# A change to a kernel

A Trainium2 kernel in Tile. Each change is traced through the code before it is run; then its result is given, and at the end why.

## The inputs

From the reference program:

~~~python
D_MODEL = 1024
BATCH = 1
SEQ = 1024
DEPTH = 1
CHUNK = 64
EPS = 1e-6
N_BRANCH = 2
CONV_DIM = D_MODEL
CONV_WIDTH = 3
SSM_EXPAND = 2
D_SSM = SSM_EXPAND * D_MODEL
SSM_HEAD_DIM = 64
SSM_HEADS = D_SSM // SSM_HEAD_DIM
SSM_GROUPS = 8
SSM_STATE = 128
SSM_CONV_WIDTH = 4
SSM_CONV_DIM = D_SSM + 2 * SSM_GROUPS * SSM_STATE
DT_MIN = 1e-3
DT_MAX = 1e-1
D_FF = 4 * D_MODEL
N_MOD = 6
kernel_name = "hybrid_shortconv_ssd_gated_trunk"
_drawn_inputs = setup_inputs
def setup_inputs(seed: int = 0) -> dict:
    key = jax.random.key(seed)
    ks = jax.random.split(key, 24)
    d_proj = sum(proj_sizes())
    f32 = jnp.float32
    def nrm(k, shape, scale):
        return jax.random.normal(k, shape, f32) * scale
    dt0 = jnp.exp(jax.random.uniform(ks[10], (DEPTH, SSM_HEADS), f32,
                                     np.log(DT_MIN), np.log(DT_MAX)))
    dt_bias = dt0 + jnp.log(-jnp.expm1(-dt0))
    return {
        "x": nrm(ks[0], (BATCH, SEQ, D_MODEL), 1.0),
        "c": nrm(ks[1], (BATCH, D_MODEL), 1.0),
        "w_ada": nrm(ks[2], (DEPTH, D_MODEL, N_MOD * D_MODEL), 0.5 * D_MODEL ** -0.5),
        "b_ada": nrm(ks[3], (DEPTH, N_MOD * D_MODEL), 0.02),
        "ln1": 1.0 + nrm(ks[4], (DEPTH, D_MODEL), 0.1),
        "ln2": 1.0 + nrm(ks[5], (DEPTH, D_MODEL), 0.1),
        "w_in": nrm(ks[6], (DEPTH, D_MODEL, d_proj), D_MODEL ** -0.5),
        "conv_w": nrm(ks[7], (DEPTH, CONV_WIDTH, CONV_DIM), CONV_WIDTH ** -0.5),
        "ssm_conv_w": nrm(ks[8], (DEPTH, SSM_CONV_WIDTH, SSM_CONV_DIM), SSM_CONV_WIDTH ** -0.5),
        "ssm_conv_b": nrm(ks[9], (DEPTH, SSM_CONV_DIM), 0.01),
        "dt_bias": dt_bias,
        "a_log": jnp.log(jax.random.uniform(ks[11], (DEPTH, SSM_HEADS), f32, 1.0, 16.0)),
        "d_skip": 1.0 + nrm(ks[12], (DEPTH, SSM_HEADS), 0.1),
        "ssm_norm_w": 1.0 + nrm(ks[13], (DEPTH, D_SSM), 0.1),
        "w_conv_out": nrm(ks[14], (DEPTH, CONV_DIM, D_MODEL), CONV_DIM ** -0.5),
        "w_ssm_out": nrm(ks[15], (DEPTH, D_SSM, D_MODEL), D_SSM ** -0.5),
        "w_o": nrm(ks[16], (DEPTH, D_MODEL, D_MODEL), D_MODEL ** -0.5),
        "w_up": nrm(ks[17], (DEPTH, D_MODEL, D_FF), D_MODEL ** -0.5),
        "w_down": nrm(ks[18], (DEPTH, D_FF, D_MODEL), D_FF ** -0.5),
        "final_norm": 1.0 + nrm(ks[19], (D_MODEL,), 0.1),
    }
def setup_inputs(seed=0):
    import zlib
    import numpy as np
    out = dict(_drawn_inputs(seed))
    spreads = {}
    factors = {'ssm_conv_b': 8.0, 'd_skip': 7.332, 'ssm_norm_w': 3.407}
    for name, (base, spread) in spreads.items():
        noise = np.random.default_rng([zlib.crc32(name.encode()), seed]).standard_normal(out[name].shape)
        drawn = base * np.exp(spread * noise) if base else spread * noise
        out[name] = __import__('jax').numpy.asarray(drawn.astype(out[name].dtype))
    for name, factor in factors.items():
        out[name] = (out[name] * factor).astype(out[name].dtype)
    return out
~~~

## The kernel

This version passes the check below.

~~~python
import concourse.bass as bass
import concourse.tile as tile
from concourse import mybir
from concourse.masks import make_identity, make_upper_triangular
F32 = mybir.dt.float32
F32R = mybir.dt.float32r
I32 = mybir.dt.int32
AF = mybir.ActivationFunctionType
ALU = mybir.AluOpType
PSUM = bass.MemoryType.PSUM
DRAM = bass.MemoryType.DRAM
P = 128
T = 1024
H = 512
KT = 8
NH = 32
NG = 8
NC_ = 8
EPS = 1e-6
RSQRT_SEED = 0x5F3759DF
PARTS = ((0, 512, (1, 4, 6)), (512, 256, (1, 3, 4, 6)), (768, 256, (2, 5)))
LN1, LN2, FNORM = 0, 8, 16
CONVW = 24
SCW = CONVW + 24
SCB = SCW + 128
SNW = SCB + 32
BADA = SNW + 16
DSK = BADA + 48
NPAR = DSK + 16
def hybrid_trunk(tc, xT, par, hrows, crow, wada1, wada2, win, wdt, wco, wso, wo, wup, wdn, out):
    nc = tc.nc
    pe, act, dve, pool, sp = nc.tensor, nc.scalar, nc.vector, nc.gpsimd, nc.sync
    def tt(o, a, b, op, eng=dve):
        return eng.tensor_tensor(out=o, in0=a, in1=b, op=op)
    def stt(o, a, s, b, op0, op1):
        return dve.scalar_tensor_tensor(out=o, in0=a, scalar=s, in1=b, op0=op0, op1=op1)
    def tsc(o, a, s1, s2, op0, op1, eng=dve):
        return eng.tensor_scalar(out=o, in0=a, scalar1=s1, scalar2=s2, op0=op0, op1=op1)
    hs = [slice(0, H), slice(H, T)]
    cp = tc.alloc_tile_pool(name="const", bufs=1)
    wp = tc.alloc_tile_pool(name="weights", bufs=4)
    dp = tc.alloc_tile_pool(name="scratch", bufs=1, space=DRAM)
    mm = tc.alloc_tile_pool(name="mm", bufs=4, space=PSUM)
    prm = cp.tile([P, NPAR], F32, name="prm")
    ident = cp.tile([P, P], F32, name="ident")
    tri = cp.tile([P, P], F32, name="tri")
    ones = cp.tile([P, P], F32, name="ones")
    mcol = cp.tile([P, 48], F32, name="mcol")
    s1c = cp.tile([P, 8], F32, name="s1c")
    s2c = cp.tile([P, 8], F32, name="s2c")
    g1c = cp.tile([P, 8], F32, name="g1c")
    gl_d = dp.tile([16, P, T], F32, name="gl_d")
    y_d = dp.tile([16, P, T], F32, name="y_d")
    ac_d = dp.tile([NH, T], F32, name="ac_d")
    ssq_d = dp.tile([NG, T], F32, name="ssq_d")
    rst_d = dp.tile([NG, T], F32, name="rst_d")
    def load_raw(src):
        raw = wp.tile([P, T], F32, name="wraw", bufs=3)
        sp.dma_start(raw, src)
        return raw
    def load_w(src, raw=None):
        if raw is None:
            raw = load_raw(src)
        hi = wp.tile([P, T], F32R, name="whi")
        act.copy(hi, raw)
        lo = wp.tile([P, T], F32R, name="wlo")
        tt(lo, raw, hi.bitcast(F32), ALU.subtract)
        return hi, lo
    def split(hi, lo, src):
        act.copy(hi, src)
        tt(lo, src, hi.bitcast(F32), ALU.subtract)
    def shift_split(hi, lo, src, col):
        act.activation(hi, src, AF.Identity, bias=col)
        stt(lo, src, col, hi.bitcast(F32), ALU.add, ALU.subtract)
    def mm3(outs, wh, wl, xh, xl, start, stop):
        for o, h_, l_ in zip(outs, xh, xl):
            pe.matmul(o, lhsT=wh, rhs=h_, start=start, stop=False)
            pe.matmul(o, lhsT=wh, rhs=l_, start=False, stop=False)
        for o, h_ in zip(outs, xh):
            pe.matmul(o, lhsT=wl, rhs=h_, start=False, stop=stop)
    def proj(w, xh, xl, nk=KT, base=0, halves=(0, 1), width=H):
        wh, wl = w
        ps = [mm.tile([P, H], F32, name="mm")[:, :width] for _ in halves]
        for k in range(nk):
            c0 = base + k * P
            mm3(ps, wh[:, c0:c0 + P], wl[:, c0:c0 + P], [xh[k][h] for h in halves], [xl[k][h] for h in halves],
                k == 0, k == nk - 1)
        return ps
    def rsqrt_eps(tp, src, scale, shape, tag):
        m = tp.tile(shape, F32, name=tag + "m")
        tsc(m, src, scale, EPS, ALU.mult, ALU.add)
        r = tp.tile(shape, F32, name=tag + "r")
        ri = r.bitcast(I32)
        tsc(ri, m.bitcast(I32), -0.5, RSQRT_SEED, ALU.mult, ALU.add)
        t = tp.tile(shape, F32, name=tag + "t")
        for _ in range(3):
            tt(t, r, r, ALU.mult)
            stt(t, t, -0.5, m, ALU.mult, ALU.mult)
            stt(r, t, 1.5, r, ALU.add, ALU.mult)
        return r
    class Stats:
        def __init__(self, tp, pp, eng, nsum, tag=0, width=H):
            self.tp, self.pp, self.eng, self.nsum, self.tag, self.w = tp, pp, eng, nsum, tag, width
            self.n = 0
        def cols(self, sq, first, last):
            if first:
                self.st = self.pp.tile([P, H], F32, name="st")
            for j in range(self.w // P):
                pe.matmul(self.st[:, j:j + 1], lhsT=sq[:, j * P:j * P + P], rhs=ones[:, 0:1],
                          start=first and j == 0, stop=last, skip_group_check=True)
        def add(self, src):
            n, self.n = self.n, self.n + 1
            acc = self.nsum and n == 0
            s_ = self.tp.tile([P, H], F32, name="sacc" if acc else f"ssq{self.tag}", bufs=2)[:, :self.w]
            act.activation(s_, src, AF.Square)
            if acc:
                self.acc = s_
            elif n < self.nsum:
                tt(self.acc, self.acc, s_, ALU.add, eng=self.eng)
                if n == self.nsum - 1:
                    self.cols(self.acc, True, n == 7)
            else:
                self.cols(s_, n == 0, n == 7)
            if n == 7:
                st = self.st
                nb = self.w // P
                r = rsqrt_eps(self.tp, st[:, 0:nb], 1.0 / T, [P, nb], f"n{nb}")
                dg = self.tp.tile([P, 4, P], F32, name="sdg", bufs=1)[:, 0:nb, :]
                tt(dg, ident.unsqueeze(1).broadcast_to([P, nb, P]), r.unsqueeze(2).broadcast_to([P, nb, P]), ALU.mult)
                self.rb = self.pp.tile([P, H], F32, name="st")[:, :self.w]
                pe.matmul(self.rb, lhsT=ones, rhs=dg.rearrange("p j t -> p (j t)"), start=True, stop=True)
    up = tc.alloc_tile_pool(name="u", bufs=1, side="right")
    uh = [[up.tile([P, H], F32R, name=f"uh{k}{h}") for h in (0, 1)] for k in range(KT)]
    ul = [[up.tile([P, H], F32R, name=f"ul{k}{h}") for h in (0, 1)] for k in range(KT)]
    d0 = tc.alloc_tile_pool(name="dtc", bufs=1, side="right")
    dt_t = d0.tile([P, NC_, NH], F32, name="dt_t")
    de_t = d0.tile([P, NC_, NH], F32, name="de_t")
    acum = d0.tile([P, NC_, NH], F32, name="acum")
    edec = d0.tile([P, NC_, NH], F32, name="edec")
    hw = d0.tile([P, 128], F32, name="hw")
    hb = d0.tile([P, 32], F32, name="hb")
    with tc.tile_pool(name="p0", bufs=2) as p0, tc.tile_pool(name="p0x", bufs=1) as p0x, \
            tc.tile_pool(name="ps0", bufs=2, space=PSUM) as ps0:
        cb = p0x.tile([P, T], F32, name="cb")
        ct = p0.tile([P, T], F32, name="ct", tag="glt")
        dve.memset(ones, 1.0)
        make_identity(nc, ident)
        make_upper_triangular(nc, tri, val=1.0, diag=True)
        crw = p0.tile([1, T], F32, name="crw", tag="glt")
        sp.dma_start(crw, crow)
        sp.dma_start(prm, par)
        for h in (0, 1):
            ps = mm.tile([P, H], F32, name="mm")
            pe.matmul(ps, lhsT=ones[0:1, :], rhs=crw[:, hs[h]], start=True, stop=True)
            act.activation(ct[:, hs[h]], ps, AF.Tanh, scale=0.5)
            stt(cb[:, hs[h]], ct[:, hs[h]], 1.0, ps, ALU.add, ALU.mult)
        xt = [[p0x.tile([P, H], F32, name=f"x{k}{h}") for h in (0, 1)] for k in range(KT)]
        for h in (0, 1):
            for k in range(KT):
                sp.dma_start(xt[k][h], xT[k, :, hs[h]])
        def gemv(w_, o, eng):
            if eng is dve:
                dve.tensor_tensor_reduce(out=w_, in0=w_, in1=cb, scale=0.5, scalar=prm[:, BADA + o:BADA + o + 1],
                                         op0=ALU.mult, op1=ALU.add, accum_out=mcol[:, o:o + 1])
            else:
                tt(w_, w_, cb, ALU.mult, eng=pool)
                ga = p0.tile([P, 1], F32, name="ga")
                act.activation(w_, w_, AF.Copy, accum_out=ga)
                stt(mcol[:, o:o + 1], ga, 0.5, prm[:, BADA + o:BADA + o + 1], ALU.mult, ALU.add)
        rbs = []
        for h in (0, 1):
            st = Stats(p0, ps0, pool if h else dve, 8, h)
            for k in range(KT):
                st.add(xt[k][h])
            rb = p0x.tile([P, H], F32, name=f"rb{h}")
            act.copy(rb, st.rb)
            rbs.append(rb)
        ws = []
        sps = [[None, None] for _ in range(4)]
        for h in (0, 1):
            for f in range(4):
                pl, nm = (mm, "mm") if f < 2 else (ps0, ("sx", "st")[h])
                sps[f][h] = pl.tile([P, H], F32, name=nm)
        for j in range(KT):
            wa = []
            for q in (0, 1):
                w_ = p0.tile([P, T], F32, name="wada", bufs=4)
                sp.dma_start(w_, wada1[j, :, q])
                wa.append(w_)
            if j in (0, 1):
                for f in range(2):
                    ws.append(load_w(win[2 * j + f]))
            gemv(wa[0], j, pool if j else dve)
            gemv(wa[1], 8 + j, dve)
            stt(s1c[:, j:j + 1], mcol[:, 8 + j:9 + j], 1.0, prm[:, LN1 + j:LN1 + j + 1], ALU.add, ALU.mult)
            for h in (0, 1):
                x_ = xt[j][h]
                stt(x_, x_, s1c[:, j:j + 1], rbs[h], ALU.mult, ALU.mult)
                shift_split(uh[j][h], ul[j][h], x_, mcol[:, j:j + 1])
            if j == 0:
                continue
            for jj in ((0, 1) if j == 1 else (j,)):
                for h in (0, 1):
                    for f in range(4):
                        mm3([sps[f][h]], ws[f][0][:, jj * P:jj * P + P], ws[f][1][:, jj * P:jj * P + P],
                            [uh[jj][h]], [ul[jj][h]], jj == 0, jj == KT - 1)
        def gl_evac(f, ps):
            t = p0.tile([P, T], F32, name="glt")
            for h in (0, 1):
                act.activation(t[:, hs[h]], ps[h], AF.Tanh, scale=0.5)
            act.dma_start(gl_d[f], t)
        for f in range(4):
            gl_evac(f, sps[f])
        dtb = p0x.tile([P, NH], F32, name="dtb")
        sp.dma_start(dtb, hrows[0].partition_broadcast(P))
        alg = p0x.tile([P, NH], F32, name="alg")
        sp.dma_start(alg, hrows[1].partition_broadcast(P))
        wdr = p0x.tile([P, KT, NH], F32, name="wdr")
        sp.dma_start(wdr, wdt)
        wd = p0x.tile([P, KT, 2 * NH], F32R, name="wd")
        act.copy(wd[:, :, 0:NH], wdr)
        tt(wd[:, :, NH:2 * NH], wdr, wd[:, :, 0:NH].bitcast(F32), ALU.subtract)
        dtT = p0x.tile([2 * NH, T], F32, name="dtT", tag="dact")
        for h in (0, 1):
            ps = ps0.tile([P, H], F32, name="st")
            for k in range(KT):
                pe.matmul(ps[:2 * NH], lhsT=wd[:, k, :], rhs=uh[k][h], start=k == 0, stop=False)
                pe.matmul(ps[:2 * NH], lhsT=wd[:, k, :], rhs=ul[k][h], start=False, stop=k == KT - 1)
            act.copy(dtT[:, hs[h]], ps[:2 * NH])
        sel = p0x.tile([2 * NH, NH], F32, name="sel")
        tt(sel, ident[:2 * NH, 0:NH], ident[:2 * NH, NH:2 * NH], ALU.add)
        ps = ps0.tile([P, H], F32, name="st")
        for c in range(NC_):
            pe.matmul(ps[:, c * NH:c * NH + NH], lhsT=dtT[:, c * P:c * P + P], rhs=sel, start=True, stop=True)
        C2 = NC_ * NH
        def sm(name):
            return p0x.tile([P, C2], F32, name=name)
        def as3(a):
            return a.rearrange("p (c h) -> p c h", c=NC_)
        v = sm("v")
        tt(as3(v), as3(ps[:, :C2]), dtb.unsqueeze(1).broadcast_to([P, NC_, NH]), ALU.add)
        ev = sm("ev")
        act.activation(ev, v, AF.Abs)
        act.activation(ev, ev, AF.Exp, scale=-1.0)
        den = sm("den")
        tsc(den, ev, 2.0, None, ALU.add, ALU.bypass)
        dve.reciprocal(den, den)
        tt(ev, ev, den, ALU.mult)
        z2 = sm("z2")
        tt(z2, ev, ev, ALU.mult)
        tsc(den, z2, 2.0 / 19.0, 2.0 / 17.0, ALU.mult, ALU.add)
        for n in (15, 13, 11, 9, 7, 5, 3, 1):
            tt(den, den, z2, ALU.mult)
            tsc(den, den, 2.0 / n, None, ALU.add, ALU.bypass)
        tt(den, den, ev, ALU.mult)
        dtf = dt_t.rearrange("p c h -> p (c h)")
        stt(dtf, v, 0.0, den, ALU.max, ALU.add)
        act.activation(alg, alg, AF.Exp)
        stt(as3(z2), dt_t, -1.0, alg.unsqueeze(1).broadcast_to([P, NC_, NH]), ALU.mult, ALU.mult)
        strict = p0x.tile([P, P], F32, name="strict")
        tsc(strict, tri, -1.0, 1.0, ALU.mult, ALU.add)
        ps = ps0.tile([P, H], F32, name="st")
        pe.matmul(ps[:, :C2], lhsT=tri, rhs=z2, start=True, stop=True)
        act.copy(acum.rearrange("p c h -> p (c h)"), ps[:, :C2])
        ps = ps0.tile([P, H], F32, name="st")
        pe.matmul(ps[:, :C2], lhsT=strict, rhs=z2, start=True, stop=True)
        pe.matmul(ps[:, C2:2 * C2], lhsT=ones, rhs=z2, start=True, stop=True)
        act.activation(v, ps[:, :C2], AF.Exp)
        act.activation(edec.rearrange("p c h -> p (c h)"), ps[:, C2:2 * C2], AF.Exp)
        tt(de_t.rearrange("p c h -> p (c h)"), dtf, v, ALU.mult)
        acT = p0x.tile([NH, T], F32, name="acT", tag="dact")
        for h in (0, 1):
            ps = ps0.tile([P, H], F32, name="st")
            for c in range(4):
                pe.transpose(ps[:NH, c * P:c * P + P], acum[:, 4 * h + c, :], ident)
            act.copy(acT[:, hs[h]], ps[:NH])
        act.dma_start(ac_d, acT)
        tsc(hw, prm[:, SCW:SCW + 128], 0.5, None, ALU.mult, ALU.bypass)
        tsc(hb, prm[:, SCB:SCB + 32], 0.5, None, ALU.mult, ALU.bypass)
        for f in range(4, 16):
            gl_evac(f, proj(load_w(win[f]), uh, ul))
            for i in range(3 * (f - 4), min(3 * (f - 4) + 3, 32)):
                w_ = p0.tile([P, T], F32, name="wada", bufs=4)
                sp.dma_start(w_, wada2[i])
                gemv(w_, 16 + i, dve)
        stt(s2c, mcol[:, 32:40], 1.0, prm[:, LN2:LN2 + 8], ALU.add, ALU.mult)
        tsc(g1c, mcol[:, 16:24], 0.5, None, ALU.mult, ALU.bypass)
    def gtile(g):
        return 40 + 6 * g
    p2g = [tc.alloc_tile_pool(name=f"p2g{i}", bufs=1) for i in (0, 1)]
    p2 = tc.alloc_tile_pool(name="p2", bufs=2)
    p2t = tc.alloc_tile_pool(name="p2t", bufs=2)
    psA = tc.alloc_tile_pool(name="psA", bufs=2, space=PSUM)
    psB = tc.alloc_tile_pool(name="psB", bufs=1, space=PSUM)
    psC = tc.alloc_tile_pool(name="psC", bufs=1, space=PSUM)
    def xbc_tile(win_i, ci, dst):
        ps = proj(load_w(win[win_i]), uh, ul)
        raw = p2t.tile([P, T + 3], F32, name="raw")
        pool.memset(raw[:, 0:3], 0.0)
        for h in (0, 1):
            act.copy(raw[:, 3 + H * h:3 + H * h + H], ps[h])
        a = p2t.tile([P, T], F32, name="cacc")
        tsc(a, raw[:, 3:3 + T], hw[:, 4 * ci + 3:4 * ci + 4], hb[:, ci:ci + 1], ALU.mult, ALU.add)
        for j in (2, 1, 0):
            stt(a, raw[:, j:j + T], hw[:, 4 * ci + j:4 * ci + j + 1], a, ALU.mult, ALU.add)
        act.activation(dst, a, AF.Tanh)
        stt(dst, dst, 1.0, a, ALU.add, ALU.mult)
    def proj_group(g):
        pg = p2g[g % 2]
        zs = pg.tile([P, 2, T], F32, name="zs")
        xs = pg.tile([P, 2, T], F32, name="xs")
        bf = pg.tile([P, T], F32, name="bf")
        cf = pg.tile([P, T], F32, name="cf")
        b = gtile(g)
        xbc_tile(b + 0, 2 * g, xs[:, 0, :])
        xbc_tile(b + 1, 2 * g + 1, xs[:, 1, :])
        xbc_tile(b + 2, 16 + g, bf)
        xbc_tile(b + 3, 24 + g, cf)
        for q in (0, 1):
            ps = proj(load_w(win[b + 4 + q]), uh, ul)
            for h in (0, 1):
                act.activation(zs[:, q, hs[h]], ps[h], AF.Tanh, scale=0.5)
                stt(zs[:, q, hs[h]], zs[:, q, hs[h]], 1.0, ps[h], ALU.add, ALU.mult)
        return xs, bf, cf, zs
    def ssd_group(g, xs, bf, cf, zs):
        state = None
        for c in range(NC_):
            cs = slice(c * P, c * P + P)
            acb = p2.tile([P, 4, P], F32, name="acb")
            sp.dma_start(acb, ac_d[4 * g:4 * g + 4, cs].partition_broadcast(P))
            A = psA.tile([P, 512], F32, name="A")
            pe.matmul(A[:, 0:P], lhsT=bf[:, cs], rhs=cf[:, cs], start=True, stop=True)
            pe.transpose(A[:, 128:256], xs[:, 0, cs], ident)
            pe.transpose(A[:, 256:384], xs[:, 1, cs], ident)
            pe.transpose(A[:, 384:512], bf[:, cs], ident)
            smk = p2.tile([P, P], F32, name="smk")
            tt(smk, A[:, 0:P], tri, ALU.mult)
            xd = p2.tile([P, 4, 64], F32, name="xd")
            xq = A[:, 128:384].rearrange("p (r k) -> p r k", r=4)
            tt(xd, xq, dt_t[:, c, 4 * g:4 * g + 4].unsqueeze(2).broadcast_to([P, 4, 64]), ALU.mult)
            if c < NC_ - 1:
                bt = p2.tile([P, P], F32, name="bt")
                act.copy(bt, A[:, 384:512])
                xe = p2.tile([P, 4, 64], F32, name="xe")
                tt(xe, xq, de_t[:, c, 4 * g:4 * g + 4].unsqueeze(2).broadcast_to([P, 4, 64]), ALU.mult)
            seg = p2.tile([P, 4, P], F32, name="seg")
            for r in range(4):
                hd = 4 * g + r
                tsc(seg[:, r, :], acb[:, r, :], acum[:, c, hd:hd + 1], 0.0, ALU.subtract, ALU.min)
            act.activation(seg, seg, AF.Exp)
            tt(seg, seg, smk.unsqueeze(1).broadcast_to([P, 4, P]), ALU.mult)
            Bk = psB.tile([P, 512], F32, name="B")
            for r in range(4):
                o = 64 * (r % 2)
                pe.matmul(Bk[o:o + 64, P * (r // 2):P * (r // 2) + P], lhsT=xd[:, r, :], rhs=seg[:, r, :],
                          start=True, stop=True, skip_group_check=True)
            ydv = Bk[:, 0:256].rearrange("p (q t) -> p q t", q=2)
            if c > 0:
                for q in (0, 1):
                    pe.matmul(Bk[:, 256 + P * q:256 + P * q + P],
                              lhsT=state[:, 2 * q:2 * q + 2, :].rearrange("p r k -> p (r k)"),
                              rhs=cf[:, cs], start=True, stop=True, skip_group_check=True)
                ebc = p2.tile([P, 2, P], F32, name="ebc")
                for q in (0, 1):
                    act.activation(ebc[64 * q:64 * q + 64], acb[64 * q:64 * q + 64, q::2, :], AF.Exp)
                t1 = p2.tile([P, 2, P], F32, name="t1")
                tt(t1, Bk[:, 256:512].rearrange("p (q t) -> p q t", q=2), ebc, ALU.mult)
                tt(t1, ydv, t1, ALU.add)
                src = t1
            else:
                src = ydv
            for q in (0, 1):
                col = DSK + 2 * g + q
                stt(xs[:, q, cs], xs[:, q, cs], prm[:, col:col + 1], src[:, q, :], ALU.mult, ALU.add)
            if c < NC_ - 1:
                C = psC.tile([P, H], F32, name="C")[:, 0:256]
                pe.matmul(C, lhsT=bt, rhs=xe.rearrange("p r k -> p (r k)"), start=True, stop=True)
                ns = p2.tile([P, 4, 64], F32, name="state")
                cv = C.rearrange("p (r k) -> p r k", r=4)
                if c == 0:
                    dve.tensor_copy(ns, cv)
                else:
                    tt(ns, state, edec[:, c, 4 * g:4 * g + 4].unsqueeze(2).broadcast_to([P, 4, 64]), ALU.mult)
                    tt(ns, cv, ns, ALU.add)
                state = ns
        for q in (0, 1):
            tt(xs[:, q, :], xs[:, q, :], zs[:, q, :], ALU.mult, eng=pool)
            pool.dma_start(y_d[2 * g + q], xs[:, q, :])
            act.activation(zs[:, q, :], xs[:, q, :], AF.Square)
        tt(zs[:, 0, :], zs[:, 0, :], zs[:, 1, :], ALU.add, eng=pool)
        for h in (0, 1):
            row = p2.tile([1, H], F32, name="row", bufs=1)
            ps = psC.tile([P, H], F32, name="C")
            pe.matmul(ps[0:1, :], lhsT=ones[:, 0:1], rhs=zs[:, 0, hs[h]], start=True, stop=True)
            act.copy(row, ps[0:1, :])
            act.dma_start(ssq_d[g:g + 1, hs[h]], row)
    cur = proj_group(0)
    for g in range(NG):
        ssd_group(g, *cur)
        if g < NG - 1:
            cur = proj_group(g + 1)
    for p_ in (psC, psB, psA, p2t, p2, p2g[1], p2g[0]):
        p_.release()
    ycp = [tc.alloc_tile_pool(name=f"yc{f}", bufs=1, reuse_waits="tile") for f in range(8)]
    p3 = tc.alloc_tile_pool(name="p3", bufs=2, side="right", reuse_waits="tile")
    ych, ycl = [], []
    for f in range(8):
        ccs = p3.tile([P, T], F32, name="ccs")
        v = p3.tile([P, T + 2], F32, name="vv")
        pool.memset(v[:, 0:2], 0.0)
        cps = proj(load_w(win[16 + 3 * f]), uh, ul)
        for h in (0, 1):
            act.copy(ccs[:, hs[h]], cps[h])
        xps = proj(load_w(win[17 + 3 * f]), uh, ul)
        for h in (0, 1):
            tt(v[:, 2 + H * h:2 + H * h + H], xps[h], ccs[:, hs[h]], ALU.mult)
        w0 = CONVW + 3 * f
        tsc(ccs, v[:, 2:2 + T], prm[:, w0 + 2:w0 + 3], None, ALU.mult, ALU.bypass)
        for j in (1, 0):
            stt(ccs, v[:, j:j + T], prm[:, w0 + j:w0 + j + 1], ccs, ALU.mult, ALU.add)
        bps = proj(load_w(win[18 + 3 * f]), uh, ul)
        yc = [[ycp[f].tile([P, H], F32R, name=f"yc{f}{h}{i}") for i in (0, 1)] for h in (0, 1)]
        for h in (0, 1):
            tt(ccs[:, hs[h]], bps[h], ccs[:, hs[h]], ALU.mult)
            split(yc[h][0], yc[h][1], ccs[:, hs[h]])
        ych.append([yc[0][0], yc[1][0]])
        ycl.append([yc[0][1], yc[1][1]])
    sq = p3.tile([64, P], F32, name="sq", bufs=1)
    sp.dma_start(sq, ssq_d.rearrange("g (c t) -> (g c) t", t=P))
    r = rsqrt_eps(p3, sq, 1.0 / 1024.0, [64, P], "y")
    tsc(r, r, 0.5, None, ALU.mult, ALU.bypass)
    act.dma_start(rst_d.rearrange("g (c t) -> (g c) t", t=P), r)
    p3.release()
    d0.release()
    up.release()
    sl = tc.alloc_tile_pool(name="slots", bufs=17, side="right", reuse_waits="tile")
    p4 = tc.alloc_tile_pool(name="p4", bufs=2, side="right", reuse_waits="tile")
    at = [[None, None] for _ in range(8)]
    for f in range(8):
        gt = p4.tile([P, T], F32, name="gt")
        sp.dma_start(gt, gl_d[f])
        ps = proj(load_w(wco[f]), ych, ycl)
        for h in (0, 1):
            a = sl.tile([P, H], F32, name=f"s{h}")
            stt(a, gt[:, hs[h]], 1.0, ps[h], ALU.add, ALU.mult)
            at[f][h] = a
    for p_ in reversed(ycp):
        p_.release()
    mh = [[None, None] for _ in range(8)]
    ml = [[None, None] for _ in range(8)]
    yp = [tc.alloc_tile_pool(name=f"yp{i}", bufs=1, reuse_waits="tile") for i in range(7)]
    for b in range(4):
        yh, yl = [], []
        for k in range(4):
            kk = 4 * b + k
            if k % 2 == 0:
                rb_ = p4.tile([P, T], F32, name="rb")
                sp.dma_start(rb_, rst_d[kk // 2].partition_broadcast(P))
            yr = p4.tile([P, T], F32, name="yr")
            sp.dma_start(yr, y_d[kk])
            stt(yr, yr, prm[:, SNW + kk:SNW + kk + 1], rb_, ALU.mult, ALU.mult)
            ys = yp[kk % 7].tile([P, 2, T], F32R, name="ys")
            split(ys[:, 0, :], ys[:, 1, :], yr)
            yh.append([ys[:, 0, hs[0]], ys[:, 0, hs[1]]])
            yl.append([ys[:, 1, hs[0]], ys[:, 1, hs[1]]])
        for f in range(8):
            if f % 2 == 0:
                w = load_w(wso[b, f // 2])
            gt = p4.tile([P, T], F32, name="gt")
            sp.dma_start(gt, gl_d[8 + f])
            ps = proj(w, yh, yl, nk=4, base=(f % 2) * 512)
            for h in (0, 1):
                g_ = gt[:, hs[h]]
                stt(g_, g_, 1.0, ps[h], ALU.add, ALU.mult)
                tt(at[f][h], at[f][h], g_, ALU.add)
                if b == 3:
                    mh[f][h] = sl.tile([P, H], F32R, name=f"s{h}")
                    ml[f][h] = sl.tile([P, H], F32R, name=f"s{h}")
                    split(mh[f][h], ml[f][h], at[f][h])
    for p_ in reversed(yp):
        p_.release()
    p4.release()
    xp = tc.alloc_tile_pool(name="x1", bufs=1, reuse_waits="tile")
    p6 = tc.alloc_tile_pool(name="p6", bufs=2, reuse_waits="tile")
    pst = tc.alloc_tile_pool(name="pst", bufs=2, space=PSUM)
    x1 = [[None, None] for _ in range(8)]
    u2h = [[None, None] for _ in range(8)]
    u2l = [[None, None] for _ in range(8)]
    for h in (0, 1):
        st = Stats(p6, pst, pool, 7)
        for f in range(8):
            x_ = xp.tile([P, H], F32, name=f"x{f}{h}")
            sp.dma_start(x_, xT[f, :, hs[h]])
            ps, = proj(load_w(wo[f]), mh, ml, halves=(h,))
            stt(x_, ps, g1c[:, f:f + 1], x_, ALU.mult, ALU.add)
            x1[f][h] = x_
            st.add(x_)
        for k in range(8):
            t = p6.tile([P, H], F32, name="ut")
            stt(t, x1[k][h], s2c[:, k:k + 1], st.rb, ALU.mult, ALU.mult)
            u2h[k][h] = sl.tile([P, H], F32R, name=f"s{h}")
            u2l[k][h] = sl.tile([P, H], F32R, name=f"s{h}")
            shift_split(u2h[k][h], u2l[k][h], t, mcol[:, 24 + k:25 + k])
    for b in range(8):
        hid = [p6.tile([P, 2, T], F32R, name="hid", bufs=5) for i in range(4)]
        def up_evac(i, h, ps):
            r = p6.tile([P, H], F32, name="relu", bufs=3)
            act.activation(r, ps, AF.Relu)
            act.activation(hid[i][:, 0, hs[h]], r, AF.Square)
            tt(r, r, r, ALU.mult, eng=pool)
            tt(hid[i][:, 1, hs[h]], r, hid[i][:, 0, hs[h]].bitcast(F32), ALU.subtract)
        if b == 0:
            ws = [load_w(wup[i]) for i in range(4)]
            for h in (0, 1):
                for i in range(4):
                    ps, = proj(ws[i], u2h, u2l, halves=(h,))
                    up_evac(i, h, ps)
        else:
            for i in range(4):
                ps = proj(load_w(wup[4 * b + i]), u2h, u2l)
                for h in (0, 1):
                    up_evac(i, h, ps[h])
        hh = [[t[:, 0, hs[0]], t[:, 0, hs[1]]] for t in hid]
        hl = [[t[:, 1, hs[0]], t[:, 1, hs[1]]] for t in hid]
        if b < 7:
            for f in range(8):
                if f % 2 == 0:
                    w = load_w(wdn[b, f // 2])
                ps = proj(w, hh, hl, nk=4, base=(f % 2) * 512)
                for h in (0, 1):
                    stt(x1[f][h], ps[h], mcol[:, 40 + f:41 + f], x1[f][h], ALU.mult, ALU.add)
        else:
            ws = [load_w(wdn[b, i]) for i in range(4)]
            for t0, tw, onpool in PARTS:
                h, o = t0 // H, t0 % H
                win_ = slice(o, o + tw)
                st = Stats(p6, pst, pool, 6, width=tw)
                xs_ = [x1[f][h][:, win_] for f in range(8)]
                for f in range(8):
                    ps, = proj(ws[f // 2], [[v[h][:, win_]] for v in hh], [[v[h][:, win_]] for v in hl],
                               nk=4, base=(f % 2) * 512, halves=(0,), width=tw)
                    stt(xs_[f], ps, mcol[:, 40 + f:41 + f], xs_[f], ALU.mult, ALU.add)
                    st.add(xs_[f])
                    if f in onpool:
                        act.mul(xs_[f], xs_[f], prm[:, FNORM + f:FNORM + f + 1])
                rbs_ = p6.tile([P, H], F32, name="ut")[:, :tw]
                act.copy(rbs_, st.rb)
                for f in range(8):
                    if f in onpool:
                        tt(xs_[f], xs_[f], rbs_, ALU.mult, eng=pool)
                    else:
                        stt(xs_[f], xs_[f], prm[:, FNORM + f:FNORM + f + 1], st.rb, ALU.mult, ALU.mult)
                    (sp if f % 2 else act).dma_start(out[f, :, t0:t0 + tw], xs_[f])
    for p_ in (pst, p6, xp, sl, mm, dp, wp, cp):
        p_.release()
def kernel(**inputs):
    import numpy as np
    import concourse.bacc as bacc
    from concourse.bass_utils import run_bass_kernel_spmd
    a = {k: np.asarray(v) for k, v in inputs.items()}
    D = 1024
    def cols(v):
        v = np.asarray(v)
        return v.reshape(-1, P).T
    def tiles(w, kt=KT):
        k, f = w.shape
        return np.ascontiguousarray(w.reshape(k // P, P, f // P, P).transpose(2, 1, 0, 3)).reshape(f // P, P, k)
    def kblocks(w):
        k, f = w.shape
        r = w.reshape(k // 512, 4, P, f // 256, 2, P)
        return np.ascontiguousarray(r.transpose(0, 3, 2, 4, 1, 5)).reshape(k // 512, f // 256, P, 1024)
    x = a["x"][0]
    wada = a["w_ada"][0]
    bada = a["b_ada"][0]
    w_in = a["w_in"][0]
    par = np.concatenate([
        cols(a["ln1"][0]), cols(a["ln2"][0]), cols(a["final_norm"]),
        a["conv_w"][0].reshape(3, 8, P).transpose(2, 1, 0).reshape(P, 24),
        a["ssm_conv_w"][0].reshape(4, 32, P).transpose(2, 1, 0).reshape(P, 128),
        cols(a["ssm_conv_b"][0]), cols(a["ssm_norm_w"][0]), cols(bada),
        cols(np.repeat(a["d_skip"][0], 64)),
    ], axis=1)
    order = [w_in[:, 0:2048]]
    for f in range(8):
        for base in (3072, 4096, 2048):
            order.append(w_in[:, base + 128 * f:base + 128 * f + 128])
    for g in range(8):
        order.append(w_in[:, 7168 + 256 * g:7168 + 256 * g + 256])
        order.append(w_in[:, 9216 + 128 * g:9216 + 128 * g + 128])
        order.append(w_in[:, 10240 + 128 * g:10240 + 128 * g + 128])
        order.append(w_in[:, 5120 + 256 * g:5120 + 256 * g + 256])
    adaT = wada.T.reshape(6, 8, P, D)
    arrays = {
        "xT": x.T.reshape(8, P, T),
        "par": par,
        "hrows": np.stack([a["dt_bias"][0], a["a_log"][0]]),
        "crow": a["c"],
        "wada1": adaT[0:2].transpose(1, 2, 0, 3),
        "wada2": adaT[2:].reshape(32, P, D),
        "win": tiles(np.concatenate(order, axis=1)),
        "wdt": w_in[:, 11264:].reshape(8, P, 32).transpose(1, 0, 2),
        "wco": tiles(a["w_conv_out"][0]),
        "wso": kblocks(a["w_ssm_out"][0]),
        "wo": tiles(a["w_o"][0]),
        "wup": tiles(a["w_up"][0]),
        "wdn": kblocks(a["w_down"][0]),
    }
    arrays = {f"in_{k}": np.ascontiguousarray(v) for k, v in arrays.items()}
    nc = bacc.Bacc("TRN2", target_bir_lowering=False, num_devices=1)
    aps = [nc.dram_tensor(k, v.shape, mybir.dt.from_np(v.dtype), kind="ExternalInput").ap() for k, v in arrays.items()]
    out = nc.dram_tensor("out_T", (8, P, T), F32, kind="ExternalOutput").ap()
    with tile.TileContext(nc, schedule_with_timeline_sim=True) as tc:
        hybrid_trunk(tc, *aps, out)
    r = run_bass_kernel_spmd(nc, [arrays], core_ids=[0])
    o = r.results[0]["out_T"]
    return np.ascontiguousarray(o.reshape(D, T).T).reshape(1, T, D)
~~~

## The check

Each version is built for the chip and then run in the instruction-level simulator with its race detector on. The run must end, and the outputs must be finite and agree with the reference within bounds. A version can fail by a data race, a semaphore race, a deadlock, NaN or inf, wrong values, a read of memory that it has not written, or a refusal by the build. The simulator fills memory that was never written with NaN and refuses most reads of bytes that still belong to an earlier tile. Tile gives a tile its slot at its first write; tiles of one tag take their slots in the order in which the code first writes them, while other ready work may be reordered; a deadlock over slots is found when the kernel is built. The race detector takes semaphore waits and drains, with what follows from them, as order. Queue order serves between TensorE's matmuls and transposes, except in the row-tile case below; on another engine it does not order a compute instruction's write after an earlier compute instruction's read, whatever the distance. It also counts as data races, when nothing orders them, two engines on one PSUM bank and 32-partition quadrant, reads included; two matmuls from different row tiles of one tiling mode into one bank and quadrant; and two Pool instructions in which different Q7 cores both read or both write the same 16 partitions, the cores being counted from each operand's start partition. A wait on an engine's compute instruction covers its earlier compute instructions. Most reads of SBUF or PSUM bytes last written under another tensor's name are refused, padding included.

## Change 1, to the kernel above

~~~diff
--- before.py
+++ after.py
@@ -18,6 +18,7 @@
 NC_ = 8
 EPS = 1e-6
 RSQRT_SEED = 0x5F3759DF
+WARM = 3
 PARTS = ((0, 512, (1, 4, 6)), (512, 256, (1, 3, 4, 6)), (768, 256, (2, 5)))
 LN1, LN2, FNORM = 0, 8, 16
 CONVW = 24
@@ -45,6 +46,7 @@
     ident = cp.tile([P, P], F32, name="ident")
     tri = cp.tile([P, P], F32, name="tri")
     ones = cp.tile([P, P], F32, name="ones")
+    onec = cp.tile([P, P], F32R, name="onec")
     mcol = cp.tile([P, 48], F32, name="mcol")
     s1c = cp.tile([P, 8], F32, name="s1c")
     s2c = cp.tile([P, 8], F32, name="s2c")
@@ -58,13 +60,13 @@
         raw = wp.tile([P, T], F32, name="wraw", bufs=3)
         sp.dma_start(raw, src)
         return raw
-    def load_w(src, raw=None):
+    def load_w(src, raw=None, eng=dve):
         if raw is None:
             raw = load_raw(src)
         hi = wp.tile([P, T], F32R, name="whi")
         act.copy(hi, raw)
         lo = wp.tile([P, T], F32R, name="wlo")
-        tt(lo, raw, hi.bitcast(F32), ALU.subtract)
+        tt(lo, raw, hi.bitcast(F32), ALU.subtract, eng=eng)
         return hi, lo
     def split(hi, lo, src):
         act.copy(hi, src)
@@ -116,7 +118,7 @@
             if acc:
                 self.acc = s_
             elif n < self.nsum:
-                tt(self.acc, self.acc, s_, ALU.add, eng=self.eng)
+                self.last_add = tt(self.acc, self.acc, s_, ALU.add, eng=self.eng)
                 if n == self.nsum - 1:
                     self.cols(self.acc, True, n == 7)
             else:
@@ -126,7 +128,7 @@
                 nb = self.w // P
                 r = rsqrt_eps(self.tp, st[:, 0:nb], 1.0 / T, [P, nb], f"n{nb}")
                 dg = self.tp.tile([P, 4, P], F32, name="sdg", bufs=1)[:, 0:nb, :]
-                tt(dg, ident.unsqueeze(1).broadcast_to([P, nb, P]), r.unsqueeze(2).broadcast_to([P, nb, P]), ALU.mult)
+                self.dg = tt(dg, ident.unsqueeze(1).broadcast_to([P, nb, P]), r.unsqueeze(2).broadcast_to([P, nb, P]), ALU.mult)
                 self.rb = self.pp.tile([P, H], F32, name="st")[:, :self.w]
                 pe.matmul(self.rb, lhsT=ones, rhs=dg.rearrange("p j t -> p (j t)"), start=True, stop=True)
     up = tc.alloc_tile_pool(name="u", bufs=1, side="right")
@@ -144,6 +146,7 @@
         cb = p0x.tile([P, T], F32, name="cb")
         ct = p0.tile([P, T], F32, name="ct", tag="glt")
         dve.memset(ones, 1.0)
+        dve.tensor_copy(onec, ones)
         make_identity(nc, ident)
         make_upper_triangular(nc, tri, val=1.0, diag=True)
         crw = p0.tile([1, T], F32, name="crw", tag="glt")
@@ -155,9 +158,16 @@
             act.activation(ct[:, hs[h]], ps, AF.Tanh, scale=0.5)
             stt(cb[:, hs[h]], ct[:, hs[h]], 1.0, ps, ALU.add, ALU.mult)
         xt = [[p0x.tile([P, H], F32, name=f"x{k}{h}") for h in (0, 1)] for k in range(KT)]
+        wa = {}
+        def load_ada(j):
+            for q in (1, 0):
+                wa[j, q] = p0.tile([P, T], F32, name="wada", bufs=4)
+                sp.dma_start(wa[j, q], wada1[j, :, q])
         for h in (0, 1):
             for k in range(KT):
                 sp.dma_start(xt[k][h], xT[k, :, hs[h]])
+        load_ada(0)
+        wps = mm.tile([P, H], F32, name="mm")
         def gemv(w_, o, eng):
             if eng is dve:
                 dve.tensor_tensor_reduce(out=w_, in0=w_, in1=cb, scale=0.5, scalar=prm[:, BADA + o:BADA + o + 1],
@@ -167,14 +177,18 @@
                 ga = p0.tile([P, 1], F32, name="ga")
                 act.activation(w_, w_, AF.Copy, accum_out=ga)
                 stt(mcol[:, o:o + 1], ga, 0.5, prm[:, BADA + o:BADA + o + 1], ALU.mult, ALU.add)
-        rbs = []
-        for h in (0, 1):
-            st = Stats(p0, ps0, pool if h else dve, 8, h)
+        rbs, sts = [], []
+        for h in (0, 1):
+            st = Stats(p0, ps0, pool if h else dve, 6 if h else 8, h)
             for k in range(KT):
                 st.add(xt[k][h])
             rb = p0x.tile([P, H], F32, name=f"rb{h}")
             act.copy(rb, st.rb)
             rbs.append(rb)
+            sts.append(st)
+            if h == 0:
+                for _ in range(WARM):
+                    pe.matmul(wps, lhsT=ones, rhs=xt[0][0], start=True, stop=True)
         ws = []
         sps = [[None, None] for _ in range(4)]
         for h in (0, 1):
@@ -182,20 +196,18 @@
                 pl, nm = (mm, "mm") if f < 2 else (ps0, ("sx", "st")[h])
                 sps[f][h] = pl.tile([P, H], F32, name=nm)
         for j in range(KT):
-            wa = []
-            for q in (0, 1):
-                w_ = p0.tile([P, T], F32, name="wada", bufs=4)
-                sp.dma_start(w_, wada1[j, :, q])
-                wa.append(w_)
+            if j:
+                load_ada(j)
             if j in (0, 1):
                 for f in range(2):
-                    ws.append(load_w(win[2 * j + f]))
-            gemv(wa[0], j, pool if j else dve)
-            gemv(wa[1], 8 + j, dve)
+                    ws.append(load_w(win[2 * j + f], eng=pool))
+            with tc.issue_after((sts[0].dg if j else sts[0].last_add).ins):
+                gemv(wa[j, 1], 8 + j, dve)
+            gemv(wa[j, 0], j, pool if j else dve)
             stt(s1c[:, j:j + 1], mcol[:, 8 + j:9 + j], 1.0, prm[:, LN1 + j:LN1 + j + 1], ALU.add, ALU.mult)
             for h in (0, 1):
                 x_ = xt[j][h]
-                stt(x_, x_, s1c[:, j:j + 1], rbs[h], ALU.mult, ALU.mult)
+                stt(x_, x_, s1c[:, j:j + 1], sts[0].rb if h == j == 0 else rbs[h], ALU.mult, ALU.mult)
                 shift_split(uh[j][h], ul[j][h], x_, mcol[:, j:j + 1])
             if j == 0:
                 continue
@@ -389,9 +401,12 @@
             act.activation(zs[:, q, :], xs[:, q, :], AF.Square)
         tt(zs[:, 0, :], zs[:, 0, :], zs[:, 1, :], ALU.add, eng=pool)
         for h in (0, 1):
+            sqs = p2.tile([P, 2, H], F32R, name="sqs", bufs=1)
+            split(sqs[:, 0, :], sqs[:, 1, :], zs[:, 0, hs[h]])
             row = p2.tile([1, H], F32, name="row", bufs=1)
             ps = psC.tile([P, H], F32, name="C")
-            pe.matmul(ps[0:1, :], lhsT=ones[:, 0:1], rhs=zs[:, 0, hs[h]], start=True, stop=True)
+            pe.matmul(ps, lhsT=onec, rhs=sqs[:, 0, :], start=True, stop=False)
+            pe.matmul(ps, lhsT=onec, rhs=sqs[:, 1, :], start=False, stop=True)
             act.copy(row, ps[0:1, :])
             act.dma_start(ssq_d[g:g + 1, hs[h]], row)
     cur = proj_group(0)
~~~

### Trace

1. The diff, hunk by hunk.
 - `WARM = 3` is a Python constant.
 - `onec` is a new `[P, P]` F32R tile in pool `const`.
 - `load_w` gains `eng`, used for the `lo` subtraction.
 - `Stats` stores `last_add` and `dg`.
 - `dve.tensor_copy(onec, ones)` is added after the memset.
 - `load_ada` issues tag `wada` loads, q=1 first, and `load_ada(0)` moves ahead of the statistics. `wps` is a new tile of PSUM tag `mm`.
 - The h=1 statistics use `nsum` 6, and three warm matmuls write `wps`.
 - In the j loop, `lo` goes to Pool, the scale gemv comes first under `issue_after`, and the first `stt` reads `sts[0].rb` from PSUM.
 - `ssd_group` adds `sqs` (pool `p2`, bufs=1) and replaces one fp32 matmul by two F32R ones writing all of `ps`.

2. `onec`: who writes it before the first read? `dve.memset(ones, 1.0)` and then the `tensor_copy` fill all 128x128, and 1.0 survives rounding to F32R. Its first reader is in `ssd_group(0)`, where Tile makes the dependency. Closed.

3. SBUF space, with 32 B padding per partition.
 - const: 1152 + 4*512 + 192 + 96 = 3488.
 - weights: 12288 + 16384 + 16384 = 45056.
 - u: 65536. dtc: 4096 + 512 + 128 = 4736. These four sum to 118816.
 - p0 phase. p0: glt 8192, wada 16384, ga 64, sacc/ssq0/ssq1 12288, n4 tiles 192, sdg 2048 = 39168. p0x: cb 4096, x 32768, rb 4096, dtb/alg 256, wdr 1024, wd 2048, dact 4096, sel 128, four sm 4096, strict 512 = 53120. Total 211104.
 - ssd phase. p2g 49152; p2 was 22528 and is 26624 with `sqs`; p2t 8256 + 8192 = 16448. Total 211040.
 - p3 phase: 118816 + 65536 + 20032 = 204384.
 - last phase. 3488 + 45056 + slots 17*2*2048 = 69632 + x1 32768 + p6 (hid 40960, relu 6144, ut 4096, sacc 4096, ssq0 4096, six small tags 384, sdg 2048 = 61824). Total 212768.
 The Trainium skill's SBUF page gives 224 KiB less 16 KiB of descriptor scratch, about 208 KiB, or 212992. The tightest phase leaves 224 B, where it left 736 before. It fits by this count, but a small reserve beyond the scratch would tip it. This stays as a residual risk.

4. PSUM tag `mm`, 4 slots. The first writes are crow h=0 (slot 0), crow h=1 (1), `wps` (2), then sps[0][0] (3), sps[1][0], sps[0][1] and sps[1][1]. The last three need slots 0, 1 and 2. Slots 0 and 1 are freed by the Tanh and `stt` into `cb`; slot 2 is freed by the third warm matmul. None of those waits on sps, so there is no cycle. `wps` is never read, and its three writes have start=True and are on TensorE at one tile position, so queue order serves. They read `ones` and `xt[0][0]`; the later in-place `stt` on `xt[0][0]` is a write after read that Tile tracks.

5. PSUM tag `st`, 2 slots: st(h0), rb(h0), st(h1), rb(h1). Before, rb(h0) ended at `act.copy(rb, st.rb)`. Now the `stt` at j=0, h=0 also reads it, and that line stands after the rb(h1) matmul. Does rb(h1) wait on something that waits on rb(h1)?
 The rb(h1) matmul waits for that `stt`. The `stt` needs `xt[0][0]`, `s1c[:, 0:1]` and rb(h0). `s1c[:, 0:1]` needs mcol column 8, thus `gemv(wa[0, 1], 8, dve)`, which needs `cb`, `prm`, the loaded `wada` and the edge to `sts[0].last_add`. All of these belong to h=0 or earlier.
 On DVE the h=1 rsqrt and dg precede rb(h1) and do not need it. On ACT the copy of rb(h1) is not ready, so other ready work may go ahead of it. The first reader of `rbs[1]` is the h=1 `stt`, one trip later. No cycle.

6. The same bank rb(h0) is now read by ScalarE (`act.copy`) and VectorE (`stt`). Reads against reads collide too, per the Trainium skill's PSUM page. Both go through one tile, and Tile serializes same-bank pairs of two engines within a tensor, so a semaphore lies between them. If the rb(h1) matmul takes that slot, it comes after the release, which depends on both. Closed.

7. `nsum`=6 for h=1. n=0 makes `sacc`; n=1..5 add on Pool. At n=5, `cols(acc, True, False)` gives start=True for j=0, which clears the bank's bits; columns 1..3 then find clear bits and overwrite. n=6 calls `cols(s_, False, False)` and n=7 `cols(s_, False, True)`; both accumulate into `self.st`. The sum covers eight squares. `last_add` is set for both objects, and only `sts[0]` is used: n=7 with `nsum` 8, on DVE.

8. `issue_after`: j=0 takes `sts[0].last_add.ins`, j>0 takes `sts[0].dg.ins`. Both are DVE, and the gemv inside is DVE. Edges point from later to earlier instructions, and `dg` depends only on h=0 work. `tt` returns the builder's result, so the attribute is not set from None.

9. `wada`, 4 slots. load_ada(0) fills two and load_ada(1) two; load_ada(2) waits for the j=0 gemvs, which depend on neither. j=7 is the same. Index check: `wa[j, 1]` goes to column 8+j and `wa[j, 0]` to column j, as before. j=0 uses DVE for both, while j>=1 uses Pool for q=0, with `ga` two deep and read promptly.

10. `load_w(..., eng=pool)`: `raw`, `hi` and `lo` are SBUF tiles of 128 partitions, legal for Pool, and each Q7 core keeps its own 16 partitions. The output is F32R from fp32 arithmetic. The Trainium skill does not say anything against this dtype there. The TensorE reader is on another engine and gets a semaphore.

11. `sqs`: `split` writes hi on ScalarE and lo on VectorE from `zs[:, 0, hs[h]]` after the Pool add. For h=1 the single slot waits for the two h=0 matmuls, which wait for the `split` writes and for tag `C`; that is freed by chunk 6's `tt(ns, cv, ns, ALU.add)` for h=0 and by `act.copy(row, ...)` for h=1. `row` frees at its DMA, so the chain moves forward. The matmul output is 128x512 fp32, one bank, start then accumulate. Every row holds the column sum, and row 0 goes out. The hi+lo pair keeps the precision of the sum.

12. Weighing: no race, cycle or missing write appears. The riskiest new access is the late read of `sts[0].rb`; it is closed by `stt(... sts[0].rb if h == j == 0 ...)` needing only h=0 results, with Tile's bank tracking separating it from `act.copy`. What remains is the 224 B margin in the last phase and the F32R output on Pool, both matters for the build. The forecast is a pass.

Verdict before the run: it passes the check (chance of passing: 82 in 100).

### Result

The version passed the check.

## Why change 1 passed

A near version was refused by the build:

~~~text
ValueError: Not enough space for pool "p2t" with 16.0625 kb per partition, max_allocated=0 in MemoryType.SB. There was 13.8125 kb per partition left
  Pool allocated at kernel.py:304
  line 629, in kernel: hybrid_trunk(tc, *aps, out)
  line 571, in hybrid_trunk: p_.release()
~~~

From that version to this one:

~~~diff
--- before.py
+++ after.py
@@ -401,12 +401,11 @@
             act.activation(zs[:, q, :], xs[:, q, :], AF.Square)
         tt(zs[:, 0, :], zs[:, 0, :], zs[:, 1, :], ALU.add, eng=pool)
-        sqs = p2.tile([P, 2, T], F32R, name="sqs", bufs=1)
-        sqh, sql = sqs[:, 0, :], sqs[:, 1, :]
-        split(sqh, sql, zs[:, 0, :])
-        for h in (0, 1):
+        for h in (0, 1):
+            sqs = p2.tile([P, 2, H], F32R, name="sqs", bufs=1)
+            split(sqs[:, 0, :], sqs[:, 1, :], zs[:, 0, hs[h]])
             row = p2.tile([1, H], F32, name="row", bufs=1)
             ps = psC.tile([P, H], F32, name="C")
-            pe.matmul(ps, lhsT=onec, rhs=sqh[:, hs[h]], start=True, stop=False)
-            pe.matmul(ps, lhsT=onec, rhs=sql[:, hs[h]], start=False, stop=True)
+            pe.matmul(ps, lhsT=onec, rhs=sqs[:, 0, :], start=True, stop=False)
+            pe.matmul(ps, lhsT=onec, rhs=sqs[:, 1, :], start=False, stop=True)
             act.copy(row, ps[0:1, :])
             act.dma_start(ssq_d[g:g + 1, hs[h]], row)
~~~

The place where the near version broke is SBUF while `ssd_group` runs. The change adds `sqs` to pool `p2` on top of `onec`.

The line that keeps it right is `sqs = p2.tile([P, 2, H], F32R, name="sqs", bufs=1)`, written inside `for h in (0, 1)`. It takes 2\*512\*4 = 4096 B per partition. The two halves use one slot in turn, and the second waits for the matmuls of the first.

The near version wrote `[P, 2, T]` once, 8192 B. Its message gives the rule that decides: pool `p2t` needs 16.0625 kb (16448 B) and 13.8125 kb (14144 B) was left, so it was 2304 B short. Halving `sqs` returns 4096 B, so 18240 B is left and 1792 B stays spare.

The code agrees: before `p2t` the near version holds 118816 + 49152 + 30720 = 198688 B. Adding 14144 gives a ceiling of 212832 B.

The last phase counts 212768 B by the code, so its spare is likely only 64 B; no message covers that phase.

The late read of `sts[0].rb` closes too, since it needs only h=0 results.

The trace in hindsight. The forecast was right. Step 3 decided it: its 211040 B for the ssd phase and 16448 B for `p2t` recount correctly.

False in step 3: "leaves 224 B, where it left 736 before". Against the ceiling of 212832 B that the message and the code's sizes give, the figures are 64 and 576. Step 12 repeats the 224 B. The 208 KiB came from a skill page that says "about"; the message implies 160 B less.

Step 5's "The rb(h1) matmul waits for that `stt`" is unproven: `st` of h=1 is already read by then, so its slot may be the free one. Either way no cycle follows.

The result settles that every phase fits and that the build accepts F32R output on Pool. The simulator pass settles nothing about the chip.

To carry over. When a change adds a tile to a pool in a nearly full phase, add up every pool live in each phase in bytes, and treat a skill page's approximate SBUF size as approximate when the margin is a few hundred bytes.
